# A change to a kernel

A Trainium2 kernel in Tile. Each change is traced through the code before it is run; then its result is given, and at the end why.

## The inputs

From the reference program:

~~~python
D_MODEL = 1024
BATCH = 1
SEQ = 256
DEPTH = 2
GRID_W = 64
CTX_LEN = 256
EPS = 1e-6
N_Q_HEADS = 8
N_KV_HEADS = 2
HEAD_DIM = 64
Q_PER_KV = N_Q_HEADS // N_KV_HEADS
ATTN_WIDTH = N_Q_HEADS * HEAD_DIM
KV_WIDTH = N_KV_HEADS * HEAD_DIM
Q_BLOCK = 128
ROPE_THETA = 10000.0
POOL_WINDOWS = (2, 4, 8, 16)
POOL_GROUP = 128
POOL_WIDTH = POOL_GROUP * len(POOL_WINDOWS)
SG_GROUPS = 4
SG_GROUP_WIDTH = 128
SG_CHUNK = 128
SG_WIDTH = SG_GROUPS * SG_GROUP_WIDTH
CONV_WIDTH = 512
CONV_K = 3
EVEN_IN = ATTN_WIDTH + 2 * KV_WIDTH + POOL_WIDTH
ODD_IN = 2 * SG_WIDTH + 3 * CONV_WIDTH
MIX_WIDTH = ATTN_WIDTH + POOL_WIDTH
N_GROUPS = 4
EXPERTS_PER_GROUP = 4
N_EXPERTS = N_GROUPS * EXPERTS_PER_GROUP
TOP_K = 2
D_EXPERT = 256
ROPE_THETA_2 = 500000.0
NEG_INF = -1e30
NORM_EPS = 1e-6
POS_OFFSET_MAX = 512
PARTIAL_ROT = HEAD_DIM // 4
N_BRANCH = 4
BRANCH_W = 4 * HEAD_DIM
D_FF = 4 * D_MODEL
MLA_HEADS = 4
MLA_NOPE = 64
MLA_ROPE = 32
MLA_V = 64
MLA_Q_LORA = 256
MLA_KV_LORA = 128
def setup_inputs(seed=0):
    out = dict(first_inputs(seed))
    for name, value in second_inputs(seed + 1).items():
        if name != "x":
            out[name + "_2"] = value
    return out
def setup_inputs(seed=0):
    import zlib
    import numpy as np
    out = dict(_drawn_inputs(seed))
    spreads = {}
    factors = {'q_gain': 6.211,
     'k_gain': 5.76,
     'sg_gain': 2.795,
     'router_g_b': 8.0,
     'router_e_b': 8.0,
     'norm1_g_2': 2.725,
     'mla_q_norm_g_2': 8.0,
     'mla_kv_norm_g_2': 8.0,
     'fox_f_bias_2': 3.177,
     'final_g_2': 2.725}
    for name, (base, spread) in spreads.items():
        noise = np.random.default_rng([zlib.crc32(name.encode()), seed]).standard_normal(out[name].shape)
        drawn = base * np.exp(spread * noise) if base else spread * noise
        out[name] = __import__('jax').numpy.asarray(drawn.astype(out[name].dtype))
    for name, factor in factors.items():
        out[name] = (out[name] * factor).astype(out[name].dtype)
    return out
~~~

## The kernel

This version passes the check below. Parts that the changes do not touch are left out, as marked.

~~~python
from contextlib import ExitStack
import numpy as np
import concourse.bass as bass
import concourse.tile as tile
from concourse import mybir
from concourse.bass import ds
from concourse._compat import with_exitstack
F32 = mybir.dt.float32
F32R = mybir.dt.float32r
BF16 = mybir.dt.bfloat16
I32 = mybir.dt.int32
AF = mybir.ActivationFunctionType
ALU = mybir.AluOpType
AX = mybir.AxisListType
PSUM = bass.MemoryType.PSUM
D = 1024
S = 256
NK = 8
EPS = 1e-6
NEG = -1.0e30
CAP = 64
# ... lines 22 to 26 left out
def _lay(table, sizes):
    at = 0
    for name, n in sizes:
        table[name] = (at, n)
        at += n
    return at
NPF = _lay(PF, [("c", 8), ("cc", 8), ("mod_b0", 48), ("mod_b1", 48), ("n1g", 16), ("n2g", 16),
                ("pool_scale", 4), ("sg_gain", 4), ("conv", 12), ("n1g2", 16), ("n2g2", 16),
                ("fing", 8), ("qng", 4), ("kvng", 2)])
NPB = _lay(PB, [("qg", 64), ("kg", 64), ("sg_b", 512), ("rb0", 20), ("rb1", 20),
                ])
# ... lines 38 to 44 stand in the diff
PLAN = (2, 1, 1, 1, 1, 4, 6, 2, 1, 1, 0, 0, 0, 0, 0, 0)
def build(tc, I, O, stop=None, probe=None):
    nc = tc.nc
    V, A, G, T = nc.vector, nc.scalar, nc.gpsimd, nc.tensor
    es = ExitStack()
    with es:
        const = es.enter_context(tc.tile_pool(name="const", bufs=1))
        ring = es.enter_context(tc.tile_pool(name="ring", bufs=4))
# ... lines 53 to 71 left out
        def C(name):
            if name in C1T:
                a, n = C1T[name]
                return cst1[:, a:a + n]
            a, n = CT[name]
            return cst[:, a:a + n]
# ... lines 78 to 81 left out
        c1 = b1.enter_context(tc.tile_pool(name="c1", bufs=1))
        ring_b = b1.enter_context(tc.tile_pool(name="ring_b", bufs=7))
        pb = c1.tile([128, NPB], F32, name="pb")
        cst1 = c1.tile([128, NC1], F32, name="cst1")
# ... lines 86 to 88 left out
        ident, ones = C("ident"), C("ones")
# ... lines 90 to 104 left out
        def split(src, hi, lo):
            A.copy(hi, src)
            V.tensor_sub(lo, src, hi.bitcast(F32))
# ... lines 108 to 125 left out
        def mm3(out, ws, xs, first, last, skip=False):
            T.matmul(out, ws[0], xs[0], start=first, stop=False, skip_group_check=skip)
            T.matmul(out, ws[0], xs[1], start=False, stop=False, skip_group_check=skip)
            T.matmul(out, ws[1], xs[0], start=False, stop=last, skip_group_check=skip)
        def pair(shape, name, pool, bufs=1):
            return (pool.tile(shape, F32R, name=name + "h", tag=name + "h", bufs=bufs),
                    pool.tile(shape, F32R, name=name + "l", tag=name + "l", bufs=bufs))
        def token_linear(name, j0, a, done, ncol=512, alloc=acc, between=lambda: None, need=None):
            blocks = (0, 1)
            pss = {b: alloc("tm") for b in blocks}
            nh = 2048 // ncol
            for k in range(NK):
                kk = k % nh
                if need is None:
# ... lines 140 to 150 left out
                for b in blocks:
                    for n, aa in enumerate(a):
                        at = pick(aa, lambda z: z[:, k, 128 * b:128 * b + 128])
                        ps = pss[b][:, n * ncol:n * ncol + ncol]
                        first = k == 0 and n == 0
                        T.matmul(ps, at[0], ww[0], start=first, stop=False, skip_group_check=True)
# ... lines 157 to 159 left out
            for b in blocks:
# ... lines 161 to 169 left out
        class Norm:
            def __init__(self, small, anchor, nk=NK, router=None, tag=("sq", 3)):
# ... lines 172 to 174 left out
                if anchor is not None:
                    A.activation(self.tb, anchor, AF.Sqrt, bias=epst, scale=0.0)
                if router:
                    gain, shift, layer = router
                    self.turned = [[sps("ut"), sps("ut")], [sps("ut"), ops("ut")]]
                    self.rw = c1.tile([128, NK, 20], F32, name="rw", tag="rw")
                    nc.scalar.dma_start(self.rw, I[f"rw{layer}"])
                    self.ug = c1.tile([128, NK, S], F32, name="ug", tag="ug")
# ... lines 183 to 185 left out
                    self.sl = c1.tile([128, 20], F32, name="sl", tag="sl")
                    V.tensor_tensor(self.sl, self.ps[:, 128:148], B(f"rb{layer}"), op=ALU.add)
            def columns(self, sq, last):
                for b in range(2):
                    T.matmul(self.ps[:, b:b + 1], sq[:, 128 * b:128 * b + 128], ones[:, 0:1],
                             start=(self.n == 0 and b == 0 and not self.router), stop=last, skip_group_check=True)
# ... lines 192 to 211 left out
            def finish(self, dim=D, after=None, pool=None):
                rc = (pool or self.small).tile([128, 2], F32, name="rc", tag="rc", bufs=2)
                rs = const.tile([128, 2], F32, name="rs", tag="rs", bufs=2)
                A.activation(rs, self.ps[:, 0:2], AF.Sqrt, bias=epst, scale=1.0 / dim)
                if after:
                    A.activation(self.tb, rs[:, 0:1], after, scale=0.0)
                V.reciprocal(rc, rs)
                if self.router:
                    self.lg = c1.tile([128, 2, 20], F32, name="lg", tag="lg")
                    for b in range(2):
                        V.scalar_tensor_tensor(self.lg[:, b], self.ps[:, 32 + 32 * b:52 + 32 * b], rc[:, b:b + 1],
                                               self.sl, op0=ALU.mult, op1=ALU.add)
                return rc
        class RowNorm:
# ... lines 226 to 234 left out
            def finish(self, pool):
                r = pool.tile([128, S], F32, name="rn", tag="rn")
                A.activation(r, self.ps[:, :S], AF.Sqrt, bias=epst, scale=1.0 / D)
                V.reciprocal(r, r)
                return r
        def row_rms(x, small):
# ... lines 241 to 243 left out
            return norm.finish(c1)
# ... lines 245 to 251 left out
        def rms(x, nk, small, tag=("sq", 3), each=lambda k: None):
# ... lines 253 to 256 left out
            return norm.finish(128 * nk)
        def rms_folded(x, small):
# ... lines 259 to 266 left out
            return norm.finish()
        def modulate2(x, r, gain, shift, out, small):
            def step(k):
# ... lines 270 to 272 left out
                V.scalar_tensor_tensor(out[1][:, k], f, shift[:, k:k + 1], out[0][:, k].bitcast(F32),
                                       op0=ALU.add, op1=ALU.subtract)
            return step
        zero = c1.tile([128, 512], BF16, name="zero")
# ... lines 277 to 282 left out
        strib = c1.tile([128, 128], BF16, name="strib")
        onesb = c1.tile([128, 128], BF16, name="onesb")
        cpad = c1.tile([128, NK, 64], F32, name="cpad")
# ... lines 286 to 288 left out
        mods = [c1.tile([128, 48, 2], F32, name=f"mod{i}") for i in range(2)]
        selm = C("sel")
        class Conditions:
            def __init__(self, small, alloc=acc):
                self.small, self.ps, self.blocks, self.alloc = small, None, [], alloc
            def add(self, n, fill=0):
                for _ in range(n):
                    if self.ps is None:
                        self.ps = self.alloc("mps")
                    layer, j = left.pop(0)
                    at = len(self.blocks)
                    assert not self.blocks or self.blocks[-1] == (layer, j - 1)
                    self.blocks.append((layer, j))
                    for h in range(2):
                        w = chunk(f"mod{layer}", 2 * j + h).rearrange("p (k n) -> p k n", k=4)
                        for k in range(4):
                            T.matmul(self.ps[32 * k:32 * k + 32, :], cpad[:, 4 * h + k, 32 - 2 * at:64 - 2 * at],
                                     w[:, k, :], start=(at == 0 and h == 0), stop=(h == 1),
# ... lines 307 to 319 stand in the diff
                             start=True, stop=True)
                b = F(f"mod_b{layer}")[:, 4 * j:4 * (j + n)].rearrange("p (i q) -> p i q", q=4)
                V.tensor_tensor(mods[layer][:, 4 * j:4 * (j + n), :].rearrange("p (i q) r -> p i q r", q=4),
                                p2[:, 0:8 * n].rearrange("p (q i r) -> p i q r", q=4, r=2),
                                b.unsqueeze(3).to_broadcast([128, n, 4, 2]), op=ALU.add)
                self.ps, self.blocks = None, []
        def more(n, small):
            c = Conditions(small)
            c.add(n)
            c.finish()
        left = [(i, j) for i in range(2) for j in range(12)]
        def mod_gain(layer, part, row, gain, name):
            g = c1.tile([128, NK], F32, name=name)
            V.scalar_tensor_tensor(g, mods[layer][:, 8 * part:8 * part + 8, row], 1.0, gain,
# ... lines 334 to 337 left out
        def moe(layer, norm, rc, work, blocks):
            small = work
            lg, shift = norm.lg, norm.router[1]
            cond = Conditions(work)
            cond.add(blocks)
            def t(n, name):
                return small.tile([128, 2, n], F32, name=name, tag=name)
            def red(out, in_, op):
                V.tensor_reduce(out, in_, axis=AX.X, op=op)
# ... lines 347 to 350 left out
            first = C("first")
            FG = first.unsqueeze(1).to_broadcast([128, 2, 4])
            FE = first.unsqueeze(1).unsqueeze(1).to_broadcast([128, 2, 4, 4])
# ... lines 354 to 364 left out
            V.tensor_tensor(e2, le, b4(em), op=ALU.subtract)
            A.activation(e2, e2, AF.Exp)
            V.tensor_tensor(ge, gl, bc(gm, 4), op=ALU.subtract)
            A.activation(ge, ge, AF.Exp)
            V.tensor_tensor(oe, gl, bc(gm, 4), op=ALU.is_equal)
# ... lines 370 to 373 left out
            V.tensor_tensor(og, oe, bc(om, 4), op=ALU.is_equal)
# ... lines 375 to 378 left out
            V.tensor_tensor(ox, pr, b4(m1), op=ALU.is_equal)
            V.tensor_tensor(ox, ox, FE, op=ALU.mult)
            red(omx, ox, ALU.max)
            V.tensor_tensor(o1, ox, b4(omx), op=ALU.is_equal)
            V.tensor_tensor(pn, pr, o1, op=ALU.subtract)
            red(m2, pn, ALU.max)
            V.tensor_tensor(ox, pn, b4(m2), op=ALU.is_equal)
            V.tensor_tensor(ox, ox, FE, op=ALU.mult)
            red(omx, ox, ALU.max)
            V.tensor_tensor(o2, ox, b4(omx), op=ALU.is_equal)
            og4 = b4(og.unsqueeze(3))
# ... lines 390 to 402 left out
            V.tensor_tensor(m1, m1, gp.unsqueeze(2).to_broadcast([128, 2, 4, 1]), op=ALU.mult)
# ... lines 404 to 412 left out
            cn = small.tile([128, 16], F32, name="cn", tag="cn")
# ... lines 414 to 416 left out
            V.tensor_copy(cn, rp[:, 32:48])
            P(f"cw{layer}", cw)
            def slots(n, ranks, weights):
                shape = [128, n, CAP]
                oh = small.tile([128, 2, n, CAP], F32R, name="oh", tag=f"oh{n}", bufs=2 if n == 4 else 1)
                ow = small.tile([128, 2, n, CAP], F32, name="ow", tag=f"ow{n}", bufs=2 if n == 4 else 1)
                for b in range(2):
                    V.tensor_tensor(oh[:, b], C("slot").unsqueeze(1).to_broadcast(shape),
                                    ranks[:, b].unsqueeze(2).to_broadcast(shape), op=ALU.is_equal)
                    V.tensor_tensor(ow[:, b], oh[:, b].bitcast(F32),
                                    weights[:, b].unsqueeze(2).to_broadcast(shape), op=ALU.mult)
                return oh, ow
            flip = [0]
            def gather(oh, n):
                w = n * CAP
# ... lines 432 to 434 left out
                else:
                    xg = c1.tile([128, NK, w], F32, name="ug", tag="ug")
# ... lines 437 to 474 left out
            def turn(hh, spread, sfx=""):
# ... lines 476 to 484 left out
                V.tensor_scalar(back, tp[:, 256:512], 0.0, None, op0=ALU.is_gt)
                V.tensor_reduce(cws, tp[:, 256:512], axis=AX.X, op=ALU.add)
                return ht, back, cws
            def down(turned, dns, first, last):
# ... lines 489 to 491 left out
                for q in range(2):
# ... lines 493 to 501 left out
                    V.scalar_tensor_tensor(lo, yp, cws, hi.bitcast(F32), op0=ALU.mult, op1=ALU.subtract)
                for m in range(NK):
                    for n in range(2):
                        T.matmul(ys[m // 2][:, S * (m % 2):S * (m % 2) + S],
                                 yg[n][:, 128 * m:128 * m + 128], back,
                                 start=(first and m % 2 == 0 and n == 0), stop=last and n == 1,
                                 skip_group_check=True)
                return yg[0]
            g2 = const.tile([128, NK], F32, name=f"g2_{layer}")
            def collect(m):
                residual(m, ys[m // 2][:, S * (m % 2):S * (m % 2) + S], g2[:, m:m + 1])
            quarter = {}
            def prepare(q):
                oh, ow = slots(4, (rkp if q else rk)[:, :, 4 * q:4 * q + 4], (cwp if q else cw)[:, :, 4 * q:4 * q + 4])
                if q == 0:
                    late = t(1, "late")
                    V.scalar_tensor_tensor(late, rk[:, :, 0:1], 0.0, rc.unsqueeze(2), op0=ALU.mult, op1=ALU.add)
                    for q_ in range(2):
                        for b in range(2):
                            cols = slice(512 * q_, 512 * q_ + 512)
                            V.scalar_tensor_tensor(al[b][:, cols], norm.turned[q_][b], late[:, b],
# ... lines 523 to 573 stand in the diff
                            iota.unsqueeze(1).to_broadcast(shape), op=ALU.is_equal)
            rkp, cwp = t(16, "rkp"), t(16, "cwp")
            for dst_, src_ in ((rkp, rk), (cwp, cw)):
# ... lines 577 to 599 stand in the diff
                for b in range(2):
# ... lines 601 to 614 stand in the diff
                return w
            def overflow(ranks, weights, gus, dns):
                oh, ow = slots(2, ranks, weights)
                xo = gather(oh, 2)
# ... lines 619 to 625 stand in the diff
            experts = {}
            def weights_of(step, h, e):
                if (step, h, e) not in loaded:
                    if step < 2:
# ... lines 630 to 644 stand in the diff
                        ow = quarter[q][1]
                        hs[step - 1] = turn(hs[step - 1],
                                            lambda b: ow[:, b, 2 * h_:2 * h_ + 2].rearrange("p e s -> p (e s)"))
                if step == 3 and not layer:
                    rotary()
                if step < 8:
                    q, h_ = divmod(step, 2)
                    hs[step] = up(quarter[q][0], 128 * h_, lambda h, e: weights_of(step, h, e), turned)
                    if h_ == 0 and q < 3:
# ... lines 654 to 664 stand in the diff
                            overflow_any(0)
                            with tc.If(rest > 2):
                                for i in range(1, 4):
                                    overflow_any(i)
                if step:
                    yg = down(hs.pop(step - 1), lambda e: weights_of(step - 1, 2, e), step == 1, step == 8)
            for key in [k for k in loaded if k[0] == 7]:
                del loaded[key]
            norm = None if layer else RowNorm(small, yg[:, 0:1].bitcast(F32))
            return collect, norm
        trig = const.tile([128, 2, 2, 28], F32, name="trig")
        def rotary():
            ang = c1.tile([128, 2, 28], F32, name="ang")
            posf = c1.tile([128, 2], F32, name="posf")
            posi = c1.tile([128, 2], I32, name="posi")
            nc.sync.dma_start(posi, I["pos"])
            V.tensor_copy(posf, posi)
            V.tensor_tensor(ang, C("inv").rearrange("p (b n) -> p b n", b=2),
                            posf.unsqueeze(2).to_broadcast([128, 2, 28]), op=ALU.mult)
            MAGIC = 12582912.0
            C1 = 6.28125
            C2 = float(np.float32(TWO_PI - C1))
            C2 = float(np.frombuffer(np.uint32(np.frombuffer(np.float32(C2).tobytes(), np.uint32)[0] & 0xFFFFF000).tobytes(), np.float32)[0])
            C3 = float(TWO_PI - C1 - C2)
# ... lines 689 to 695 stand in the diff
                V.scalar_tensor_tensor(r, n, -C1, ang, op0=ALU.mult, op1=ALU.add)
                V.scalar_tensor_tensor(r, n, -C2, r, op0=ALU.mult, op1=ALU.add)
                V.scalar_tensor_tensor(r, n, -C3, r, op0=ALU.mult, op1=ALU.add)
                if i == 0:
                    V.tensor_scalar(r, r, HALF_PI, None, op0=ALU.add)
                V.tensor_scalar(r, r, 3.1415925, -3.1415925, op0=ALU.min, op1=ALU.max)
                A.activation(trig[:, i], r, AF.Sin)
            P("trig", trig)
        with tc.tile_pool(name="l0", bufs=1) as wk:
            n1 = F("n1g")
            cond = Conditions(wk)
            cond.add(1, fill=4)
            nc.sync.dma_start(xT, I["xT"])
            cond.add(2, fill=4)
            rx = row_rms(xT, wk)
            cond.add(1, fill=4)
            cond.finish()
# ... lines 713 to 715 left out
            step = modulate2(xT, rx, G0, mods[0][:, 0:8, 0], a, wk)
# ... lines 717 to 720 left out
            def head_rms(x, n, tag):
# ... lines 722 to 724 left out
                V.tensor_reduce(ss, sq, axis=AX.X, op=ALU.add)
# ... lines 726 to 731 left out
            def tables(gain, tag):
                cg, sg = turned[:, 2 * tag], turned[:, 2 * tag + 1]
                cs = C("cos2d").rearrange("p (b d) -> p b d", b=2)
                sn = C("sin2d").rearrange("p (b d) -> p b d", b=2)
                G.tensor_tensor(cg, cs, gain.unsqueeze(1).to_broadcast([128, 2, 64]), op=ALU.mult)
                g5 = rs(gain.unsqueeze(1))
# ... lines 738 to 741 left out
            def rope2d(out, x, n, b, ss, table, tag):
# ... lines 743 to 750 left out
                V.tensor_tensor(out, out, ss.unsqueeze(2).to_broadcast([128, n, 64]), op=ALU.mult)
            token_linear("ein_q", 0, (a,), lambda b, ps: A.copy(
                qq[:, b], ps.rearrange("p (h d) -> p h d", d=64)), alloc=sps, need=step)
            ctxT = c1.tile([128, NK, S], F32, name="ctxT", tag="ug")
# ... lines 755 to 757 left out
            G.tensor_copy(strib, C("stri"))
# ... lines 759 to 761 left out
            step = modulate2(ctxT, rctx, G0c, mods[0][:, 0:8, 1], ac, wk)
            for k in range(NK):
                step(k)
            token_linear("ein_p", 0, (a,), lambda b, ps: A.copy(pt[:, b], ps))
# ... lines 766 to 770 left out
            def kv_done(b, ps):
                for n in range(2):
                    V.tensor_copy(kk[:, 2 * n + b],
                                  ps[:, 256 * n:256 * n + 128].rearrange("p (h d) -> p h d", d=64))
                    A.copy(va[:, 2 * n + b], ps[:, 256 * n + 128:256 * n + 256])
            cond.add(PLAN[0])
# ... lines 777 to 779 left out
            V.tensor_tensor(kc, kc, ssk[:, 0:4].unsqueeze(2).to_broadcast([128, 4, 64]), op=ALU.mult)
            V.tensor_tensor(kc, kc, B("kg").unsqueeze(1).to_broadcast([128, 4, 64]), op=ALU.mult)
# ... lines 782 to 787 left out
            for b in range(4):
                src = kk[:, b] if b < 2 else kr[:, b - 2]
                T.transpose(tp[:, 128 * b:128 * b + 128], src.rearrange("p h d -> p (h d)"), ident)
            V.tensor_copy(kT, tp)
            for b in range(2):
# ... lines 793 to 796 left out
                (A.copy if b else V.tensor_copy)(qT[:, :, 128 * b:128 * b + 128],
# ... lines 798 to 801 left out
            band = c1.tile([128, 4, 2, S], F32, name="band", tag="ug")
# ... lines 803 to 806 left out
            for g in range(4):
# ... lines 808 to 816 left out
                V.scalar_tensor_tensor(mix[1][:, 4 + g], ps[:, :S], psc, mix[0][:, 4 + g].bitcast(F32),
                                       op0=ALU.mult, op1=ALU.subtract)
            for j in range(4):
                cond.add(PLAN[1 + j])
                op_ = ops("o0")
                ptj = wk.tile([128, 2, 4, S], F32, name="p0T", tag="mixh" if j % 2 else "mixl")
                for b in range(2):
# ... lines 824 to 827 left out
                    for g in range(2):
                        sp = spg[g]
                        mx = wk.tile([128, 3], F32, name="mx", tag="mx", bufs=4)
                        V.tensor_reduce(mx[:, 0:1], sp, axis=AX.X, op=ALU.max)
# ... lines 832 to 840 left out
                        (A.copy if g else V.tensor_copy)(ptj[:, g, :, 128 * b:128 * b + 128],
# ... lines 842 to 850 left out
            cond.finish()
            c2 = Conditions(wk, tps)
            norm = Norm(wk, None, router=(mod_gain(0, 4, 0, F("n2g")[:, 0:8], "G20"), mods[0][:, 24:32, 0], 0), tag=("p0", 3))
            for cj in range(4):
# ... lines 855 to 857 left out
                for mm in range(2):
                    m = 2 * cj + mm
                    residual(m, ps[:, S * mm:S * mm + S], mods[0][:, 16 + m:17 + m, 0])
                c2.add(PLAN[8 + cj])
            norm.add2(xT, 6)
            c2.finish()
            rc = norm.finish(after=AF.Exp, pool=c1)
# ... lines 865 to 867 left out
        with tc.tile_pool(name="m0", bufs=1) as wk:
# ... lines 869 to 872 left out
            rx = norm.finish(c1)
# ... lines 874 to 879 left out
        with tc.tile_pool(name="l1", bufs=1) as wk:
            G1 = mod_gain(1, 1, 0, n1[:, 8:16], "G1")
            a = pair([128, NK, S], "a", wk)
            step = modulate2(xT, rx, G1, mods[1][:, 0:8, 0], a, wk)
            vt = wk.tile([128, 2, 4, 128], F32, name="vt", tag="vt")
            token_linear("oin_v", 0, (a,), lambda b, ps: A.copy(vt[:, b], ps.rearrange("p (g c) -> p g c", g=4)),
                         need=step)
# ... lines 887 to 890 left out
            V.tensor_reduce(ss, sq, axis=AX.X, op=ALU.add)
            A.activation(ss, ss, AF.Sqrt, bias=epst, scale=1.0 / 128)
            V.reciprocal(ss, ss)
            V.tensor_tensor(vf, vf, ss.unsqueeze(2).to_broadcast([128, 8, 128]), op=ALU.mult)
# ... lines 895 to 897 left out
            for g in range(4):
# ... lines 899 to 901 left out
                V.scalar_tensor_tensor(
                    sT[:, g].rearrange("p (b t) -> p b t", b=2),
                    ps[:, :S].rearrange("p (b t) -> p b t", b=2), F("sg_gain")[:, g:g + 1],
                    B("sg_b")[:, 128 * g:128 * g + 128].unsqueeze(1).to_broadcast([128, 2, 128]),
# ... lines 906 to 911 left out
            for part in range(4):
                for cj in range(2):
                    ps = feature_linear("oin", 2 * part + cj, a)
                    two = slice(2 * cj, 2 * cj + 2)
# ... lines 916 to 946 left out
        with tc.tile_pool(name="m1", bufs=1) as wk:
# ... lines 948 to 957 left out
def block2(tc, I, O, E):
    nc = tc.nc
    V, A, G, T = nc.vector, nc.scalar, nc.gpsimd, nc.tensor
    const, ring, xT = E["const"], E["ring"], E["xT"]
    acc, sps, tps, ops, P, C, F = (E[n] for n in ("acc", "sps", "tps", "ops", "P", "C", "F"))
# ... lines 963 to 966 left out
    with ExitStack() as es:
        wk = es.enter_context(tc.tile_pool(name="b2", bufs=1))
        cosT, sinT = E["trig"][:, 0], E["trig"][:, 1]
        def gained(gain, tag):
            hi, lo = pair([128, NK, S], tag, wk)
            def step(k):
# ... lines 973 to 991 left out
        for l in range(2):
            a, step = gained(F("n1g2")[:, 8 * l:8 * l + 8], "act")
# ... lines 994 to 1031 left out
            def rope(x, nh, a0, half):
                tm_ = at.tile([128, 2, nh, 2 * half], F32, name="rp", tag=f"rp{nh}_{half}")
                shape = [128, 2, nh, half]
# ... lines 1035 to 1077 left out
            for b in range(2):
# ... lines 1079 to 1084 left out
                for i in range(3):
                    src = z[:, 768 + 128 * i:896 + 128 * i] if i < 2 else dup4.rearrange("p a d -> p (a d)")
                    T.transpose(tp[:, 128 * i:128 * i + 128], src, ident)
                A.copy(qiT[:, :, 128 * b:128 * b + 128], tp[:, 0:384].rearrange("p (i t) -> p i t", i=3))
                for q in range(2):
                    tp = (sps if q else tps)("qkt")
                    for i in range(4):
                        src = dup[:, i].rearrange("p a d -> p (a d)") if q else z[:, 128 * i:128 * i + 128]
# ... lines 1093 to 1112 left out
            cps = tps("cum")
# ... lines 1114 to 1163 left out
            for b in range(2):
                nk = 128 * (b + 1)
                dst = sc[:, 0:128] if b == 0 else sc[:, 128:384]
# ... lines 1167 to 1186 left out
            def best(b):
                s0, s1 = (0, 128) if b == 0 else (128, 384)
                src = sc[:, s0:s1]
                for r in range(8):
# ... lines 1191 to 1193 left out
                    src = scw[:, s0:s1]
# ... lines 1195 to 1292 left out
            def finish(po, slot):
                split(po[:, :S], oT[0][:, slot], oT[1][:, slot])
# ... lines 1295 to 1352 left out
            for j in range(2):
# ... lines 1354 to 1358 left out
                for path, kT_, v0 in ((1, ksT, 64), (2, kwT, 128)):
                    attend(qk_score(nq[:, j], kT_), lambda g, b: zv[:, b, v0:v0 + 64], po,
                           gates=gate[:, :, 4 * path + 2 * j:4 * path + 2 * j + 2], guard=True, first=False,
                           last=path == 2)
# ... lines 1363 to 1374 left out
            def lift(n, q, w, gt, alloc):
# ... lines 1376 to 1382 left out
                if mixs[q] is None:
# ... lines 1384 to 1398 left out
            for q in range(4):
# ... lines 1400 to 1402 left out
                V.scalar_tensor_tensor(lo, z, 0.5, hi.bitcast(F32), op0=ALU.mult, op1=ALU.subtract)
            for cj in range(4):
# ... lines 1405 to 1409 left out
                if cj == 0:
                    a, step = gained(F("n2g2")[:, 8 * l:8 * l + 8], "oT")
                step(2 * cj)
                step(2 * cj + 1)
# ... lines 1414 to 1428 left out
            def down(cj):
                w = chunk2(f"dw{l}", cj)
                hp = hid.pop(cj)
                order = [(k, m) for m in range(NK) for k in range(2)]
                if cj < 15:
                    order.sort()
                for k, m in order:
# ... lines 1436 to 1451 left out
            def arrive(k, dn=dn, r2=r2):
                if k % 2 == 0:
# ... lines 1454 to 1456 left out
                    V.tensor_tensor(dr, dn[q].rearrange("p (m t) -> p m t", m=2),
                                    r2.unsqueeze(1).to_broadcast([128, 2, S]), op=ALU.mult)
# ... lines 1459 to 1481 left out
def host_layout(inp):
    f = lambda n: np.ascontiguousarray(np.asarray(inp[n]))
    W = {}
    def stat(w):
        k, n = w.shape
        return w.reshape(k // 128, 128, n // 256, 2, 128).transpose(2, 1, 3, 0, 4).reshape(n // 256, 128, -1)
    def mov(w):
        n = w.shape[1]
        return w.reshape(2, 4, 128, n // 512, 512).transpose(3, 0, 2, 1, 4).reshape(-1, 128, 2048)
    def kcols(w):
        k, n = w.shape
# ... lines 1493 to 1499 left out
    def put(t, table, name, v):
        at, n = table[name]
        t[:, at:at + n] = v
    mod_b = f("mod_b")
    conv = f("conv_w")[0][:, 0]
    for name, v in (("c", fm(f("c"))), ("cc", fm(f("c_ctx"))), ("mod_b0", fm(mod_b[0])),
# ... lines 1506 to 1510 left out
        put(pf, PF, name, v)
    qg, kg = f("q_gain")[0], f("k_gain")[0]
    rg_w, re_w, rg_b, re_b = f("router_g_w"), f("router_e_w"), f("router_g_b"), f("router_e_b")
    for name, v in (("qg", qg), ("kg", kg), ("sg_b", f("sg_b")),
                    ("rb0", np.concatenate([rg_b[0], re_b[0]])), ("rb1", np.concatenate([rg_b[1], re_b[1]]))):
        put(pb, PB, name, bc(v))
# ... lines 1517 to 1569 left out
    c1 = np.zeros((128, NC1), np.float32)
    p, q = r(128)[:, None], r(128)[None, :]
    put(c, CT, "ident", p == q)
    put(c, CT, "ones", 1.0)
    t = r(S)[None, :]
    put(c, CT, "tri", np.concatenate([(p <= t), (p + 128 <= t)], 1))
    put(c1, C1T, "stri", p < q)
    put(c, CT, "sel", p % 32 == r(24)[None, :])
# ... lines 1578 to 1586 left out
    put(c1, C1T, "cos2d", np.concatenate(cs, 1))
    put(c1, C1T, "sin2d", np.concatenate(sn, 1))
# ... lines 1589 to 1591 left out
            lo, hi = max(tt - wd // 2, 0), min(tt + wd - wd // 2, S)
            band[lo:hi, g, tt] = 1.0 / (hi - lo)
            band[tt, g, tt] -= 1.0
    W["band"] = band.reshape(2, 128, 4, S).transpose(1, 2, 0, 3)
    put(c1, C1T, "slot", np.broadcast_to(r(CAP)[None], (128, CAP)))
    th = np.float32(500000.0)
    fr = lambda n: (th ** (-np.arange(0, n, 2, dtype=np.float32) / np.float32(n))).astype(np.float32)
# ... lines 1599 to 1604 stand in the diff
    cmask[:, :30] = cm
    put(c, CT, "cmask", cmask)
    hs = np.zeros((128, 4, 128), np.float32)
    for h in range(4):
        hs[h:96:32, h] = -1.0
    put(c, CT, "fb", bc(f("fox_f_bias_2")))
    W["cst"], W["cst1"] = c, c1
    W["cbf"] = np.concatenate([p == q, np.where(q > p, NEG, 0.0), np.where(cm, 0.0, NEG), hs.reshape(128, -1)], 1).astype(np.float32)
    return {k: np.ascontiguousarray(v) for k, v in W.items()}
def kernel(**inputs):
# ... lines 1615 to 1618 left out
    I = {n: nc.dram_tensor(n, a.shape, mybir.dt.from_np(a.dtype), kind="ExternalInput").ap()
# ... lines 1620 to 1625 left out
~~~

## The check

Each version is built for the chip and then run in the instruction-level simulator with its race detector on. The run must end, and the outputs must be finite and agree with the reference within bounds. A version can fail by a data race, a semaphore race, a deadlock, NaN or inf, wrong values, a read of memory that it has not written, or a refusal by the build. The simulator fills memory that was never written with NaN and refuses most reads of bytes that still belong to an earlier tile. Tile gives a tile its slot at its first write; tiles of one tag take their slots in the order in which the code first writes them, while other ready work may be reordered; a deadlock over slots is found when the kernel is built. The race detector takes semaphore waits and drains, with what follows from them, as order. Queue order serves between TensorE's matmuls and transposes, except in the row-tile case below; on another engine it does not order a compute instruction's write after an earlier compute instruction's read, whatever the distance. It also counts as data races, when nothing orders them, two engines on one PSUM bank and 32-partition quadrant, reads included; two matmuls from different row tiles of one tiling mode into one bank and quadrant; and two Pool instructions in which different Q7 cores both read or both write the same 16 partitions, the cores being counted from each operand's start partition. A wait on an engine's compute instruction covers its earlier compute instructions. Most reads of SBUF or PSUM bytes last written under another tensor's name are refused, padding included.

## Change 1, to the kernel above

~~~diff
--- before.py
+++ after.py
@@ -38,7 +38,7 @@
 NCT = _lay(CT, [("ident", 128), ("ones", 128), ("tri", 512), ("inv", 56), ("cmask", 32),
                 ("fb", 8), ("sel", 24)])
 C1T = {}
-NC1 = _lay(C1T, [("stri", 128), ("cos2d", 128), ("sin2d", 128), ("slot", 64), ("first", 4), ("o14", 16), ("o15", 16)])
+NC1 = _lay(C1T, [("stri", 128), ("cos2d", 128), ("sin2d", 128), ("slot", 64), ("first", 4), ("o14", 16), ("o15", 16), ("free", 16), ("ends", 2)])
 NCB = 128 + 128 + 30 + 512
 GT = 9
 FILL = (0, 0, 0, 1, 1, 2, 1, 1, 0)
@@ -307,13 +307,18 @@
                                      tile_position=(0, 32 * k), skip_group_check=True)
                         if fill:
                             warm(fill)
-            def finish(self):
+            def keep(self):
+                if self.blocks:
+                    self.ms = self.small.tile([128, 512], F32, name="ms", tag="ms")
+                    A.copy(self.ms, self.ps)
+            def finish(self, kept=False):
                 if not self.blocks:
                     return
+                if not kept:
+                    self.keep()
+                ms = self.ms
                 n = len(self.blocks)
                 layer, j = self.blocks[0]
-                ms = self.small.tile([128, 512], F32, name="ms", tag="ms")
-                A.copy(ms, self.ps)
                 p2 = acc("m2")
                 for q in range(4):
                     T.matmul(p2[:, 2 * n * q:2 * n * q + 2 * n], ms[:, 128 * q:128 * q + 128], selm[:, 0:2 * n],
@@ -523,51 +528,25 @@
                                                    ah[b][:, cols].bitcast(F32), op0=ALU.mult, op1=ALU.subtract)
                 quarter[q] = gather(oh, 4), ow
             prepare(0)
-            cond.finish()
-            cnt = small.tile([128, 16], F32, name="cnt", tag="cnt")
-            ov = small.tile([128, 16], F32, name="ov", tag="ov")
-            ov2 = small.tile([128, 16], F32, name="ov2", tag="ov2")
-            V.tensor_scalar(ov, cn, CAP + 0.5, None, op0=ALU.is_gt)
-            for n in (2, 3):
-                V.scalar_tensor_tensor(ov, cn, n * CAP + 0.5, ov, op0=ALU.is_gt, op1=ALU.add)
-            src, dst = ov, ov2
-            for sh in (1, 2, 4, 8):
-                V.tensor_copy(dst[:, 0:sh], src[:, 0:sh])
-                V.tensor_tensor(dst[:, sh:], src[:, sh:], src[:, 0:16 - sh], op=ALU.add)
-                src, dst = dst, (cnt if src is ov else src)
-            cum = src
-            prev = dst
-            V.tensor_tensor(prev, cum, ov, op=ALU.subtract)
+            cond.keep()
             iota = C("slot")[:, 0:16]
-            ind = small.tile([128, 8, 16], F32, name="ind", tag="ind")
+            order, over, dd = (small.tile([128, 16], F32, name=n, tag=n) for n in ("order", "over", "dd"))
+            top = small.tile([128, 8], F32, name="top", tag="top")
+            two, sw = (small.tile([128, 2], F32, name=n, tag=n) for n in ("two", "sw"))
+            V.scalar_tensor_tensor(over, cn, CAP + 0.5, C("free"), op0=ALU.is_gt, op1=ALU.mult)
+            V.max(top, over)
+            V.scalar_tensor_tensor(two, top[:, 0:2], 0.0, C("ends"), op0=ALU.is_equal, op1=ALU.mult)
+            V.tensor_tensor(two, two, top[:, 0:2], op=ALU.add)
+            V.scalar_tensor_tensor(dd, iota, two[:, 0:1], C("o15"), op0=ALU.is_equal, op1=ALU.subtract)
+            V.tensor_tensor(sw[:, 0:1], iota[:, 15:16], two[:, 0:1], op=ALU.subtract)
+            V.scalar_tensor_tensor(order, dd, sw[:, 0:1], iota, op0=ALU.mult, op1=ALU.add)
+            V.scalar_tensor_tensor(dd, order, two[:, 1:2], C("o14"), op0=ALU.is_equal, op1=ALU.subtract)
+            V.tensor_tensor(sw[:, 1:2], order[:, 14:15], two[:, 1:2], op=ALU.subtract)
+            V.scalar_tensor_tensor(order, dd, sw[:, 1:2], order, op0=ALU.mult, op1=ALU.add)
+            ints = small.tile([128, 16], I32, name="ints", tag="ints")
+            intr = small.tile([128, 10], I32, name="intr", tag="intr")
+            V.tensor_copy(ints, order)
             in2 = small.tile([128, 12, 16], F32, name="in2", tag="in2")
-            def owners(name, n, at):
-                o = small.tile([128, n], F32, name=name, tag=name)
-                shape = [128, n, 16]
-                bi = at.unsqueeze(2).to_broadcast(shape)
-                V.tensor_tensor(ind[:, 0:n], cum.unsqueeze(1).to_broadcast(shape), bi, op=ALU.is_gt)
-                V.tensor_tensor(in2[:, 0:n], prev.unsqueeze(1).to_broadcast(shape), bi, op=ALU.is_gt)
-                V.tensor_tensor(ind[:, 0:n], ind[:, 0:n], in2[:, 0:n], op=ALU.subtract)
-                V.tensor_tensor(in2[:, 0:n], ind[:, 0:n], iota.unsqueeze(1).to_broadcast(shape), op=ALU.mult)
-                V.tensor_reduce(o, in2[:, 0:n], axis=AX.X, op=ALU.add)
-                return o
-            two = owners("two", 2, iota[:, 0:2])
-            ne, ok, hb = t(1, "ne"), t(1, "ok"), t(1, "hb")
-            ne, ok, hb = ne[:, 0], ok[:, 0], hb[:, 0]
-            sw = small.tile([128, 2], F32, name="sw", tag="sw")
-            order = small.tile([128, 16], F32, name="order", tag="order")
-            dd = small.tile([128, 16], F32, name="dd", tag="dd")
-            V.tensor_tensor(ne, two[:, 0:1], two[:, 1:2], op=ALU.not_equal)
-            V.scalar_tensor_tensor(ok, two[:, 0:1], 3.5, ne, op0=ALU.is_gt, op1=ALU.mult)
-            V.scalar_tensor_tensor(hb, cum[:, 15:16], 1.5, ok, op0=ALU.is_gt, op1=ALU.mult)
-            V.scalar_tensor_tensor(sw[:, 0:1], iota[:, 14:15], two[:, 0:1], ok, op0=ALU.subtract, op1=ALU.mult)
-            V.scalar_tensor_tensor(dd, iota, two[:, 0:1], C("o14"), op0=ALU.is_equal, op1=ALU.subtract)
-            V.scalar_tensor_tensor(order, dd, sw[:, 0:1], iota, op0=ALU.mult, op1=ALU.add)
-            V.scalar_tensor_tensor(sw[:, 1:2], order[:, 15:16], two[:, 1:2], hb, op0=ALU.subtract, op1=ALU.mult)
-            V.scalar_tensor_tensor(dd, order, two[:, 1:2], C("o15"), op0=ALU.is_equal, op1=ALU.subtract)
-            V.scalar_tensor_tensor(order, dd, sw[:, 1:2], order, op0=ALU.mult, op1=ALU.add)
-            ints = small.tile([128, 26], I32, name="ints", tag="ints")
-            V.tensor_copy(ints[:, 2:18], order)
             perm = small.tile([128, 12, 16], F32, name="perm", tag="perm")
             shape = [128, 12, 16]
             V.tensor_tensor(perm, order[:, 4:16].unsqueeze(2).to_broadcast(shape),
@@ -577,23 +556,44 @@
                 for b in range(2):
                     V.tensor_tensor(in2, perm, src_[:, b].unsqueeze(1).to_broadcast(shape), op=ALU.mult)
                     V.tensor_reduce(dst_[:, b, 4:16], in2, axis=AX.X, op=ALU.add)
+            in3 = in2[:, 0:8]
             def more_blocks():
-                at = small.tile([128, 8], F32, name="at", tag="at")
+                shape = [128, 8, 16]
+                ind = small.tile(shape, F32, name="ind", tag="ind")
+                ov, ov2, cnt, last = (small.tile([128, 16], F32, name=n, tag=n) for n in ("ov", "ov2", "cnt", "last2"))
                 rest = small.tile([128, 2], F32, name="rest", tag="rest")
                 off, has, pk = (small.tile([128, 8], F32, name=n, tag=n) for n in ("off", "has", "pk"))
-                V.scalar_tensor_tensor(at, ok.to_broadcast([128, 8]), 2.0, iota[:, 0:8], op0=ALU.mult, op1=ALU.add)
-                V.tensor_copy(ints[:, 18:26], owners("eid", 8, at))
-                V.tensor_copy(rest[:, 0:1], cum[:, 15:16])
-                V.scalar_tensor_tensor(rest[:, 1:2], ok, -2.0, cum[:, 15:16], op0=ALU.mult, op1=ALU.add)
-                V.tensor_scalar(rest[:, 1:2], rest[:, 1:2], 0.0, None, op0=ALU.max)
-                V.tensor_copy(ints[:, 0:2], rest)
-                shape = [128, 8, 16]
+                V.tensor_scalar(ov, cn, CAP + 0.5, None, op0=ALU.is_gt)
+                for n in (2, 3):
+                    V.scalar_tensor_tensor(ov, cn, n * CAP + 0.5, ov, op0=ALU.is_gt, op1=ALU.add)
+                V.tensor_reduce(rest[:, 0:1], ov, axis=AX.X, op=ALU.add)
+                V.tensor_scalar(last, iota, order[:, 14:15], None, op0=ALU.is_equal)
+                V.scalar_tensor_tensor(last, iota, order[:, 15:16], last, op0=ALU.is_equal, op1=ALU.add)
+                V.scalar_tensor_tensor(cnt, ov, 0.5, last, op0=ALU.is_gt, op1=ALU.mult)
+                V.tensor_tensor(ov, ov, cnt, op=ALU.subtract)
+                src, dst = ov, ov2
+                for sh in (1, 2, 4, 8):
+                    V.tensor_copy(dst[:, 0:sh], src[:, 0:sh])
+                    V.tensor_tensor(dst[:, sh:], src[:, sh:], src[:, 0:16 - sh], op=ALU.add)
+                    src, dst = dst, (cnt if src is ov else src)
+                cum, prev = src, dst
+                V.tensor_tensor(prev, cum, ov, op=ALU.subtract)
+                V.tensor_copy(rest[:, 1:2], cum[:, 15:16])
+                V.tensor_copy(intr[:, 0:2], rest)
+                i8 = iota[:, 0:8]
+                bi = i8.unsqueeze(2).to_broadcast(shape)
+                V.tensor_tensor(ind, cum.unsqueeze(1).to_broadcast(shape), bi, op=ALU.is_gt)
+                V.tensor_tensor(in3, prev.unsqueeze(1).to_broadcast(shape), bi, op=ALU.is_gt)
+                V.tensor_tensor(ind, ind, in3, op=ALU.subtract)
                 def picked(o, x):
-                    V.tensor_tensor(in2[:, 0:8], ind, x.unsqueeze(1).to_broadcast(shape), op=ALU.mult)
-                    V.tensor_reduce(o, in2[:, 0:8], axis=AX.X, op=ALU.add)
+                    V.tensor_tensor(in3, ind, x.unsqueeze(1).to_broadcast(shape), op=ALU.mult)
+                    V.tensor_reduce(o, in3, axis=AX.X, op=ALU.add)
+                picked(pk, iota)
+                V.tensor_copy(intr[:, 2:10], pk)
                 V.tensor_reduce(has, ind, axis=AX.X, op=ALU.add)
+                V.tensor_tensor(prev, prev, last, op=ALU.subtract)
                 picked(off, prev)
-                V.tensor_tensor(off, off, at, op=ALU.subtract)
+                V.tensor_tensor(off, off, i8, op=ALU.subtract)
                 V.tensor_scalar(off, off, float(CAP), -CAP - 8192.0, op0=ALU.mult, op1=ALU.add)
                 V.scalar_tensor_tensor(off, has, 8192.0, off, op0=ALU.mult, op1=ALU.add)
                 rks, cws_, res = t(8, "rks"), t(8, "cws_"), t(2, "res")
@@ -601,14 +601,12 @@
                     picked(pk, rk[:, b])
                     V.tensor_tensor(rks[:, b], pk, off, op=ALU.add)
                     picked(cws_[:, b], cw[:, b])
-                roff = small.tile([128, 1], F32, name="roff", tag="roff")
-                V.tensor_scalar(roff, ok, 8192.0, -CAP - 8192.0, op0=ALU.mult, op1=ALU.add)
-                V.tensor_scalar(res, rkp[:, :, 14:16], roff, None, op0=ALU.add)
+                V.tensor_scalar(res, rkp[:, :, 14:16], -float(CAP), None, op0=ALU.add)
                 return rks, cws_, res
             EN = mybir.EngineType
-            def value(i, engines=(EN.SP,), top=15):
+            def value(x, i, engines=(EN.SP,), top=15):
                 return nc.values_load_multi_w_load_instructions(
-                    ints[0:1, i:i + 1], engines=engines, min_val=0, max_val=top)[1][0]
+                    x[0:1, i:i + 1], engines=engines, min_val=0, max_val=top)[1][0]
             def dyn(name, idx, pool=None, queue=nc.sync):
                 w = pool.tile([128, 2048], F32, name="w", tag="w") if pool else slot_tile()
                 queue.dma_start(w, I[name][ds(idx, 1)].rearrange("o p n -> (o p) n"))
@@ -619,7 +617,7 @@
                 hh = up(xo, 0, gus)
                 down(turn(hh, lambda b: ow[:, b].rearrange("p e s -> p (e s)"), "o"), dns, False, False)
             def overflow_any(i):
-                eids = [value(18 + 2 * i + e, (EN.Pool,)) for e in range(2)]
+                eids = [value(intr, 2 + 2 * i + e, (EN.Pool,)) for e in range(2)]
                 overflow(rks[:, :, 2 * i:2 * i + 2], cws_[:, :, 2 * i:2 * i + 2],
                          lambda h, e: dyn(f"gu{layer}", eids[e] * 2 + h, ring_m, G),
                          lambda e: dyn(f"dn{layer}", eids[e], ring_m, G))
@@ -630,15 +628,13 @@
                         c = chunk(f"gu{layer}", 4 * step + 2 * e + h) if h < 2 else chunk(f"dn{layer}", 2 * step + e)
                     else:
                         if (step, e) not in experts:
-                            experts[step, e] = value(2 + 2 * step + e)
+                            experts[step, e] = value(ints, 2 * step + e)
                         i = experts[step, e]
                         c = dyn(f"gu{layer}", i * 2 + h, ring_b if step == 7 else None) if h < 2 else dyn(f"dn{layer}", i, ring if step == 7 else None)
                     loaded[step, h, e] = c
                 return loaded[step, h, e] if step == 7 else loaded.pop((step, h, e))
             hs = {}
             for step in range(9):
-                if step == 1:
-                    V.tensor_copy(g2, mods[layer][:, 40:48, 0])
                 def turned(step=step):
                     if step:
                         q, h_ = divmod(step - 1, 2)
@@ -654,11 +650,13 @@
                         prepare(q + 1)
                     if step == 1:
                         rks, cws_, res = more_blocks()
+                        cond.finish(kept=True)
+                        V.tensor_copy(g2, mods[layer][:, 40:48, 0])
                 else:
                     turned()
                     for e in range(2):
                         weights_of(7, 2, e)
-                    over, rest = (value(i, (EN.PE, EN.Activation, EN.DVE, EN.Pool), 8) for i in range(2))
+                    over, rest = (value(intr, i, (EN.PE, EN.Activation, EN.DVE, EN.Pool), 8) for i in range(2))
                     with tc.If(over > 0):
                         overflow(res, cwp[:, :, 14:16], lambda h, e: weights_of(7, h, e), lambda e: weights_of(7, 2, e))
                         with tc.If(rest > 0):
@@ -689,7 +687,7 @@
             HALF_PI = 1.5707963267948966
             for i in range(2):
                 n = c1.tile([128, 2, 28], F32, name="nturn", bufs=2)
-                r = c1.tile([128, 2, 28], F32, name="nred", bufs=2)
+                r = c1.tile([128, 2, 28], F32, name="nred", bufs=1)
                 V.tensor_scalar(n, ang, 1.0 / TWO_PI, 0.25 if i == 0 else 0.0, op0=ALU.mult, op1=ALU.add)
                 V.tensor_scalar(n, n, MAGIC, None, op0=ALU.add)
                 V.tensor_scalar(n, n, -MAGIC, None, op0=ALU.add)
@@ -1599,6 +1597,8 @@
     put(c, CT, "inv", np.tile(np.concatenate([fr(16), fr(32), fr(8)]), 2)[None])
     put(c1, C1T, "o14", (r(16) == 14)[None])
     put(c1, C1T, "o15", (r(16) == 15)[None])
+    put(c1, C1T, "free", np.where(r(16) >= 4, r(16), 0)[None])
+    put(c1, C1T, "ends", np.array([15, 14])[None])
     put(c1, C1T, "first", np.array([4.0, 3.0, 2.0, 1.0])[None])
     cm = np.concatenate([(16 * r(15)[None] + 31 <= p + 128 * b) for b in range(2)], 1)
     cmask = np.zeros((128, 32), np.float32)
~~~

### Trace

1. The hunks, in the diff's order.
   - `NC1` grows by `free` (16) and `ends` (2).
   - `Conditions.finish` is split: `keep` copies PSUM `mps` into `ms`, and `finish(kept=True)` does the selector matmuls into `acc("m2")` and the add into `mods`.
   - In `moe`, scan and owner code becomes `over`, `V.max`, `two` and two exchanges giving `order`. `ints` shrinks to 16 and `intr` (10) is new.
   - `more_blocks` now holds the scan, with `last`, `cnt`, `cum`, `prev`, `ind` and `in3`.
   - `res` subtracts a plain `CAP`, and `value` takes the tile as an argument.
   - Indices become `intr, 2 + 2*i + e`, `ints, 2*step + e` and `intr, i`.
   - The `g2` copy moves to after `cond.finish(kept=True)` in step 1.
   - `nred` drops to one buffer.
   - The host fills `free` and `ends`.

2. Constants: who writes `free` and `ends`? `c1 = np.zeros((128, NC1))` takes the new width and the tile is `c1.tile([128, NC1], ...)`. `put` broadcasts [1,16] and [1,2] rows over 128 partitions. `C` looks names up in `C1T`, so both names resolve, with the same source as `slot` and `o14`. Both widths derive from `NC1`; this closes.

3. Operand legality. `over` is [128,16] F32 from `cn` and `C("free")`, all in SBUF. `V.max(top, over)` takes 16 values to 8; the Trainium skill describes Max8 as eight comparators, one per slice, on the Vector engine. `top` is fully written before `top[:, 0:2]` is read. `two[:, 0:1]`, `sw[:, 0:1]` and `order[:, 14:15]` are F32 [P,1] pointer scalars. All start at partition 0, so no two SBUF inputs start in different quadrants. Nothing is illegal here.

4. Does `order` always stay a permutation whose first four entries are 0..3? `free` is zero below 4, so `two` entries are at least 4.
   - No overflow: `top`=(0,0) and `two`=(15,14). `sw0`=0 and `sw1`=14-14=0: identity.
   - Expert 5 only: `two`=(5,14). `sw0`=10, so order[5]=15 and order[15]=5. Then order==14 at position 14, minus `o14`, gives 0. Good.
   - Experts 15 and 5: `two`=(15,5). The first exchange is null; then `sw1`=9, order[5]=14 and order[14]=5.
   - Experts 14 and 5: order[14]=15 and order[15]=14; then `sw1`=15-5=10, order[5]=15 and order[14]=5.

5. The suspicious case is expert 14 alone: `top`=(14,0), so `two`=(14,14), a duplicate. First exchange: `sw0`=1, order[14]=15, order[15]=14. Second: order==14 holds at position 15, and `sw1`=15-14=1. `dd` is +1 at 15 and -1 at 14, so order becomes 14 at 14 and 15 at 15. It is a permutation with expert 14 in the last pair, so the duplicate is harmless.

6. The scan buffers: does `cnt` get overwritten while still wanted? `cnt` holds `(ov>0.5)*last` until `ov` is reduced by it. Then sh=1 writes `ov2` from `ov`, sh=2 writes `cnt` from `ov2`, sh=4 writes `ov2`, and sh=8 writes `cnt`. So `cum`=`cnt` and `prev`=`ov2`, and `ov` is intact for `prev = cum - ov`. The old value of `cnt` is dead by sh=2, and each pass writes both parts of its destination.

7. Block offsets. Suppose expert 5 has `cn`=140, so `ov`=2, and `last`[5]=1. `rest[:, 0]`=2; after subtraction `ov`=1, `cum` reaches 1 and `prev`[5]=0. For i=0, `ind` picks 5, `pk`=5 and `has`=1. `prev - last`=-1, so `off` = -64-64-8192+8192 = -128, the second extra block. The first extra block uses `rkp[14:16] - 64`. For an expert not in `last`, `off` at i=`prev` is -64, the first extra block. For an empty i, `has`=0 leaves `off` below -8192, so no slot matches. `prev` is changed only after `ind` has used it. Offsets agree.

8. Ranges. `cn` sums to 512 over 256 tokens with top 2; k extra blocks of one expert need more than 64*k tokens, so at most seven arise (seven experts at 65), below `top`=8. `rest` never exceeds that, and `overflow_any` covers eight. If `over > 0`, the last pair holds any overflow experts numbered 4 and up; overflow of experts 0..3 stays in `ov` and is handled by `rest`. When the pair itself has no overflow, its member ranks under 64 go negative and match nothing.

9. Register reads. `ints` is written by `V.tensor_copy(ints, order)` before the step loop; step 2 reads 4,5 and step 7 reads 14,15, which are the positions of experts for steps 2..7. `intr[:, 0:2]` and `intr[:, 2:10]` are written in step 1, and read at step 8 as 0, 1 and 2..9. Tile orders the reads; no element is unwritten.

10. `ms` and PSUM. `cond.keep()` copies `mps` where `finish` used to, so the bank is still let go there. `ms` is a one-buffer tag in `work`, and no printed `Conditions` in `moe` takes another before `finish(kept=True)`. With empty `blocks` both calls do nothing. Could the late `acc("m2")` wait for ever on a slot held by `ys`? The printed `down` first writes `ys` with `start=(first and ...)` at step 1, after the `finish` line in the same trip, so `m2` takes its slot earlier and frees it at the `mods` add. The lines assigning `ys` and the `up` tiles to pools are left out. The four matmuls into `m2` write disjoint columns of one bank, each closed at once, so no partial sum is lost.

11. `g2` and `mods`. `g2` is copied right after `finish`, and `collect` reads it only after `moe` returns. The old copy at step 1's start is removed with no printed reader between. Layer 0's columns 40:48 are blocks 10 and 11; four plus six of `PLAN[0:5]` come before, so they arrive in this `cond`, and the `mods` add precedes the copy as a traced dependency.

12. Remaining. `in3` is a view of `in2`, so sharing with the `rkp` loop is tracked. `nred` with one buffer makes the second trip wait for the first `Sin`, which does not depend on the second trip. Space: `over`, `last2`, `top`, `intr` and 72 bytes of constants come against `at`, `eid`, `roff`, `ne`, `ok`, `hb` and the shorter `ints`, and `nred` gives 224 bytes back: no meaningful growth.

13. Weighing. The arithmetic holds in every case tried, the duplicate `two` included, and no new read precedes its writer. The riskiest new access is the late `m2` slot; it is closed as far as printed by its first write standing before step 1's `down`. Only the unseen pool assignment keeps some doubt. The forecast is that the version passes.

Verdict before the run: it passes the check (chance of passing: 83 in 100).

### Result

The version passed the check.

## Why change 1 passed

A near version read memory that it had not written, or went out of bounds:

~~~text
RuntimeError: Attempt to read data for sbuf tensor mod1_115 (id: 18) accessed memory that's uninitialized
~~~

From that version to this one:

~~~diff
--- before.py
+++ after.py
@@ -636,6 +636,4 @@
             hs = {}
             for step in range(9):
-                if step == 1:
-                    V.tensor_copy(g2, mods[layer][:, 40:48, 0])
                 def turned(step=step):
                     if step:
@@ -654,4 +652,5 @@
                         rks, cws_, res = more_blocks()
                         cond.finish(kept=True)
+                        V.tensor_copy(g2, mods[layer][:, 40:48, 0])
                 else:
                     turned()
~~~

The place most easily broken is the copy of `mods` into `g2`. `cond.finish(kept=True)` now stands inside step 1, after `more_blocks()` and before `down`, and its `V.tensor_tensor(mods[layer]...)` add is what writes this `cond`'s columns. `V.tensor_copy(g2, mods[layer][:, 40:48, 0])` reads 40:48, so it must follow the add in code order, because Tile traces a read only against writes already issued. The passing version puts it directly after `finish`.

The near version differs only there. It copies under `if step == 1:` at the head of the trip, while the add comes later in the same trip. Its message names `mod1_115`, read uninitialized.

Layer 0 does not fail. Blocks 0 to 9 come from 1+2+1 and then `PLAN[0:5]` (6). Blocks 10 and 11 come from `c2.add(PLAN[8 + cj])` (1, 1, 0, 0), and `c2.finish()` writes them before `moe`. In layer 1 the last blocks likely come from the `moe` `cond` itself; its call and `blocks` value are left out, but 4+6+2 in `PLAN[5:8]` makes twelve. The rule is the message's: most reads of bytes never written are refused, this `V.tensor_copy` among them. In the printed code `g2` is read only in `collect`, which `moe` returns.

On a chip. No chip run of this version is shown, and a pass in the simulator leaves that open.

The trace in hindsight. Step 11 decided it, and its ordering claim stands: the add precedes the copy. Its account of layer 0 is false: "so they arrive in this `cond`". Four plus six gives blocks 0 to 9; blocks 10 and 11 come from `c2`, finished before `moe`. The copy depends on this `cond` in layer 1, as the message shows. Step 8 is false in "holds any overflow experts numbered 4 and up": `V.max` feeds only two, so with 5, 6 and 7 over, 7 and 6 go in the pair and 5 stays in `ov`, which `rest` serves. Neither alters the finding. Step 10 rested on unprinted pool assignments; the pass settles that the late `m2` slot does not deadlock.

To carry over. When a call that writes a tile is moved later in a loop, find each copy that reads that tile and check it stands after the call, separately for each layer, since another call may fill the same columns in only one of them.
